# A change to a kernel

A Trainium2 kernel in raw Bass. Each change is traced through the code before it is run; then its result is given, and at the end why.

## The inputs

From the reference program:

~~~python
D_MODEL = 1024
BATCH = 1
SEQ = 1024
DEPTH = 1
POOL_WINDOWS = (2, 4, 8, 16)
POOL_GROUP = D_MODEL // 8
POOL_WIDTH = POOL_GROUP * len(POOL_WINDOWS)
N_HEADS = 8
HEAD_DIM = 64
ATTN_WIDTH = N_HEADS * HEAD_DIM
KV_LATENT = 128
IDX_HEADS = 8
IDX_DIM = 64
TOPK_MAX = 256
Q_BLOCK = 128
D_FF = 4 * D_MODEL
NUM_BUCKETS = 32
MAX_DISTANCE = 128
MAX_EXACT = NUM_BUCKETS // 2
ALPHA = (2 * DEPTH) ** 0.25
BETA = (8 * DEPTH) ** -0.25
LN_EPS = 1e-5
MIX_WIDTH = POOL_WIDTH + ATTN_WIDTH
SPLIT_SIZES = (POOL_WIDTH, ATTN_WIDTH, KV_LATENT, IDX_HEADS * IDX_DIM, IDX_DIM, IDX_HEADS)
D_IN = sum(SPLIT_SIZES)
SPLIT_POINTS = tuple(int(v) for v in np.cumsum(SPLIT_SIZES)[:-1])
kernel_name = "hymba_pool_dsa_deepnorm_trunk"
_drawn_inputs = setup_inputs
def setup_inputs(seed: int = 0) -> dict:
    key = jax.random.key(seed)
    ks = jax.random.split(key, 20)
    def nrm(k, shape, scale):
        return jax.random.normal(k, shape, jnp.float32) * scale
    L = DEPTH
    return {
        "x": nrm(ks[0], (BATCH, SEQ, D_MODEL), 1.0),
        "emb_ln_g": 1.0 + nrm(ks[1], (D_MODEL,), 0.02),
        "emb_ln_b": nrm(ks[2], (D_MODEL,), 0.02),
        "rel_bias": nrm(ks[3], (NUM_BUCKETS, N_HEADS), 0.5),
        "w_in": nrm(ks[4], (L, D_MODEL, D_IN), D_MODEL ** -0.5),
        "pool_w": nrm(ks[5], (L, len(POOL_WINDOWS), POOL_GROUP, POOL_GROUP), POOL_GROUP ** -0.5),
        "pool_scale": 1.0 + nrm(ks[6], (L, POOL_WIDTH), 0.02),
        "kv_norm_g": 1.0 + nrm(ks[7], (L, KV_LATENT), 0.02),
        "w_uk": nrm(ks[8], (L, KV_LATENT, N_HEADS, HEAD_DIM), KV_LATENT ** -0.5),
        "w_uv": nrm(ks[9], (L, KV_LATENT, N_HEADS, HEAD_DIM), KV_LATENT ** -0.5 * BETA),
        "w_o": nrm(ks[10], (L, MIX_WIDTH, D_MODEL), MIX_WIDTH ** -0.5 * BETA),
        "ln1_g": 1.0 + nrm(ks[11], (L, D_MODEL), 0.02),
        "ln1_b": nrm(ks[12], (L, D_MODEL), 0.02),
        "w_up": nrm(ks[13], (L, D_MODEL, D_FF), D_MODEL ** -0.5),
        "w_down": nrm(ks[14], (L, D_FF, D_MODEL), D_FF ** -0.5 * BETA),
        "ln2_g": 1.0 + nrm(ks[15], (L, D_MODEL), 0.02),
        "ln2_b": nrm(ks[16], (L, D_MODEL), 0.02),
    }
def setup_inputs(seed=0):
    import zlib
    import numpy as np
    out = dict(_drawn_inputs(seed))
    spreads = {}
    factors = {'emb_ln_b': 2.691,
     'rel_bias': 6.246,
     'pool_scale': 8.0,
     'kv_norm_g': 8.0,
     'ln1_g': 2.713,
     'ln1_b': 2.799,
     'ln2_g': 2.853,
     'ln2_b': 2.857}
    for name, (base, spread) in spreads.items():
        noise = np.random.default_rng([zlib.crc32(name.encode()), seed]).standard_normal(out[name].shape)
        drawn = base * np.exp(spread * noise) if base else spread * noise
        out[name] = __import__('jax').numpy.asarray(drawn.astype(out[name].dtype))
    for name, factor in factors.items():
        out[name] = (out[name] * factor).astype(out[name].dtype)
    return out
~~~

## The kernel

This version passes the check below. Parts that the changes do not touch are left out, as marked.

~~~python
from contextlib import ExitStack
import numpy as np
import concourse.bass as bass
from concourse import mybir
F32 = mybir.dt.float32
F32R = mybir.dt.float32r
ALU = mybir.AluOpType
ACT = mybir.ActivationFunctionType
P = 128
S = 1024
D = 1024
KT = D // P
CHUNK = 512
CB = CHUNK // P
NB = S // P
HEADS = 8
HD = 64
# ... lines 18 to 28 left out
NEAR = 2 * P
FWIN = NEAR + P
# ... lines 31 to 45 left out
    return hot
def chunk_uses(c):
# ... lines 48 to 54 stand in the diff
        out = []
        for step in range(32 * c, 32 * c + 32 + 5):
            out += attention_step(c, step)
        return out
    names = ["vecs"] + [("xT", 0, k) for k in range(KT)] + chunk_uses(0)
    names += [("near", n) for n in range(4)] + [("ql", 0, h) for h in range(HEADS)]
# ... lines 61 to 67 stand in the diff
    return names
def block_head(m):
    c, r = divmod(m, 32)
    pair, r = divmod(r, 2 * HEADS)
    return CB * c + 2 * pair + r % 2, r // 2
def attention_step(c, step):
    lo, hi = 32 * c, 32 * c + 32
    out = []
    if step % 2 == 1 and lo <= step - 3 < hi:
        out += [("pv", (step - 3) // 2)]
    if step < hi:
        out += [("tr", step, t) for t in range((block_head(step)[0] + 4) // 4)]
    if step % 4 == 2 and lo <= step - 6 < hi:
# ... lines 81 to 86 stand in the diff
    G = {name: k for k, name in enumerate(uses)}
    TR = {name: n + 1 for n, name in enumerate(name for name in uses if name[0] == "tr")}
    VALUES = {name: n + 1 for n, name in enumerate(name for name in uses if name[0] == "vv")}
    EV = {name: sum(1 for n in uses[:k + 1] if n[0] not in ("proj", "rT", "pv")) for name, k in G.items()}
# ... lines 91 to 97 left out
    with ExitStack() as ctx:
# ... lines 99 to 104 left out
        def bank(name):
            if name[0] == "x1T" and name[2] == 1:
                return g_bank[(G[name] - name[3] + 2 + name[3] % 2) % 4]
            return g_bank[G[name] % 4]
        arena_at = -(-nc.sbuf_base // 32) * 32
        sb("arena", [P, (arena_at - nc.sbuf_base + int(116.25 * KB)) // 4])
        def part(name, kb, shape, dt=F32):
            return nc.alloc_sbuf_tensor_at(name, shape, dt, offset=arena_at + int(kb * KB))
# ... lines 113 to 122 left out
        near_up = part("near_up", 32, [P, HEADS, NEAR])
        wuk_raw = part("wuk_raw", 32, [P, HEADS * HD])
        hots = part("hots", 34, [NBUCKET, FWIN])
        bias_row = part("bias_row", 35.5, [HEADS, FWIN])
# ... lines 127 to 141 left out
        gains = part("gains", 104.25, [P, 2, D])
        latT = part("latT", 112.25, [P, S])
        v_part = [part(f"v_part{n}", kb, [P, D], F32R) for n, kb in enumerate((72, 76, 104.25, 108.25, 112.25))]
# ... lines 145 to 154 left out
        lat_val = part("lat_val", 78.25, [P, CB, LAT])
        val = part("val", 80.25, [P, 2, CHUNK])
# ... lines 157 to 162 stand in the diff
        emb_rows_g = part("emb_rows_g", 88.25, [P, 2, D])
        emb_stage = part("emb_stage", 96.25, [P, 2, D])
        rows = sb("rows", [P, CB, D])
# ... lines 166 to 173 left out
        wuv_hi = sb("wuv_hi", [P, HEADS * HD], F32R)
        wuv_lo = sb("wuv_lo", [P, HEADS * HD], F32R)
# ... lines 176 to 189 left out
        csum = sb("csum", [P, NB])
        crstd = sb("crstd", [P, NB])
        top8 = sb("top8", [P, 2, 8])
        neg_max = sb("neg_max", [P, 2])
        exp_sum = sb("exp_sum", [P, 2, 4])
        exp_rec = sb("exp_rec", [P, 2, 4])
# ... lines 196 to 203 stand in the diff
        def other_half(v):
            return other0[:, v // 2 % 2, :] if v < 16 else qT[:, 0, v // 2 % 2 * 2 * P:v // 2 % 2 * 2 * P + 2 * P]
# ... lines 206 to 216 left out
        x_in = [sem(f"x_in{b}") for b in range(NB)]
# ... lines 218 to 222 left out
        rows_in = sem("rows_in")
        spilled = sem("spilled")
        bias_out = sem("bias_out")
        bias_in = sem("bias_in")
        stored = sem("stored")
        g_full = sem("g_full")
        g_evac = sem("g_evac")
        bias_row_ready = sem("bias_row_ready")
# ... lines 231 to 239 left out
        xhat_ready = sem("xhat_ready")
        proj_full = sem("proj_full")
        emb_rows = sem("emb_rows")
# ... lines 243 to 250 left out
        iq_lo_ready = sem("iq_lo_ready")
# ... lines 252 to 265 left out
        wuv_lo_ready = sem("wuv_lo_ready")
        v_lo_ready = sem("v_lo_ready")
        cells_zero = sem("cells_zero")
        pv_full = sem("pv_full")
# ... lines 270 to 275 left out
        latT_hi_ready = sem("latT_hi_ready")
# ... lines 277 to 293 left out
        wo_added = sem("wo_added")
        y_added = sem("y_added")
# ... lines 296 to 302 stand in the diff
        U = {name: n for n, name in enumerate(units)}
        dve_lo = [n for n in units if n in (("ik", 0), ("c", 0), ("iq", 0, 0), ("iq", 0, 1), ("iq", 0, 2), ("iq", 0, 3))
                  or n[:2] == ("mlp", 1) or n[:3] == ("wo", 1, 1)]
        pool_lo = [n for n in units if n not in dve_lo]
        LO = {name: (lo_dve, n + 1) for n, name in enumerate(dve_lo)}
        LO.update({name: (lo_pool, n + 1) for n, name in enumerate(pool_lo)})
# ... lines 309 to 324 left out
        def wait_unit_done(eng, c, g, j, past=0):
            if j < GT:
                eng.wait_ge(g_full, g * GT + (past * GT + EV[("mlp", c, 0)] + j))
# ... lines 328 to 333 left out
        def wait_product(eng, name):
            if name[0] == "mlp":
                wait_unit_done(eng, name[1], name[2] // GUNITS, name[2] % GUNITS)
            elif name[0] != "wo":
                eng.wait_ge(g_full, EV[name])
# ... lines 339 to 342 left out
        def split_lo(eng, name, sem_lo, at=None):
            n = U[name]
            eng.wait_ge(hi_ready, n + 1 if at is None else at)
            eng.tensor_tensor(parts_of(name, lo_tile(name)), parts_of(name, wring[n % 4]),
                              parts_of(name, hi_tile(name)).bitcast(F32), ALU.subtract).then_inc(sem_lo, 1)
# ... lines 348 to 352 left out
        def _(sp):
# ... lines 354 to 396 left out
            def load_stage(b):
                sp.wait_ge(spilled, 16 * (NB + max(b - 1, 0)))
                sp.dma_start(emb_stage[:, b % 2, :], spilld[CB + b]).then_inc(stage_in, 16)
            def store_stage(b):
                sp.wait_ge(emb_rows, CB + b + 1)
                sp.dma_start(spilld[CB + b], emb_stage[:, b % 2, :]).then_inc(spilled, 16)
            def load_mlp_unit(c, g, j):
                first = U[("mlp", c, 0)]
                sem_lo, lo_base = LO[("mlp", c, 0)]
# ... lines 406 to 415 left out
            def store(b):
                sp.wait_ge(out_rows, b + 1)
                sp.dma_start(outd[b], rows[:, b, :]).then_inc(stored, 16)
            def load_units(names):
                for name in names:
                    load_unit(name)
            for b in range(CB):
                sp.dma_start(rows[:, b, :], xd[b]).then_inc(x_in[b], 16)
# ... lines 424 to 428 left out
            load_unit(units[1])
            load_unit(units[2])
            load_unit(units[3])
            sp.dma_start(wuk_raw[:, :], w_uk.rearrange("o c h d -> (o c) (h d)")).then_inc(late_in, 16)
            sp.dma_start(relb[:, :], rel_bias).then_inc(late_in, 16)
            sp.dma_start(hots[:, :], buckets).then_inc(late_in, 16)
# ... lines 435 to 455 stand in the diff
            sp.wait_ge(spilled, 16 * NB)
            sp.wait_ge(g_full, EV[("xT", 1, KT - 1)])
# ... lines 458 to 464 stand in the diff
            load_units(units[U[("wo", 1, 0, 0)]:U[("wo", 1, 1, 0)]])
            sp.wait_ge(spilled, 16 * (NB + CB))
            sp.wait_ge(masked, 64)
            for b in range(CB):
                sp.dma_start(score[:, b, :], spilld[CB + b]).then_inc(rows_in, 16)
            sp.wait_ge(pv_full, 32)
# ... lines 471 to 473 left out
            for n, (b, at) in enumerate(LAST_ROWS):
                sp.wait_ge(out_rows, CB + n + 1)
                sp.dma_start(outd[CB + b][:, at], score[:, b, at]).then_inc(stored, 16)
            sp.wait_ge(stored, 16 * (NB + 1))
        def pooling(eng, c, link):
            for g, w in enumerate(WINDOWS):
                u = uT[:, g % 2, :]
                eng.wait_ge(g_evac, EV[("u", c, g)])
# ... lines 482 to 491 left out
                if g >= 2:
                    eng.wait_ge(g_full, EV[("po", c, g - 2)])
# ... lines 494 to 497 left out
                at = w - 1 if c == 0 else 0
# ... lines 499 to 502 left out
        def x_lo(eng, what, c, sem_lo, affine=None):
            for k in range(KT):
                if affine and k % 2:
                    gain, bias = affine
                    eng.wait_ge(g_evac, EV[(what, c, k)])
                    eng.tensor_scalar(val[:, k % 2, :], bank((what, c, k))[:, :], gain[:, k:k + 1], bias[:, k:k + 1],
                                      ALU.mult, ALU.add).then_inc(val_ready, 1)
                    eng.wait_ge(val_ready, (0 if what == "xT" else 4 + 4 * c) + k // 2 + 1)
                eng.wait_ge(g_evac, EV[(what, c, k)])
                eng.tensor_tensor(xlo[:, k, :], val[:, k % 2, :], xhi[:, k, :].bitcast(F32), ALU.subtract).then_inc(sem_lo, 1)
# ... lines 513 to 532 left out
        def keys_queries_lo(eng, c, link, between=None):
            eng.wait_ge(g_evac, EV[("ik", c)])
            at = slice(c * CHUNK, (c + 1) * CHUNK)
# ... lines 536 to 549 left out
        def mlp_lo(eng, c, g, last, before=None):
# ... lines 551 to 563 left out
        def _(pool):
# ... lines 565 to 578 left out
            for i in range(2):
                pool.memset(score[:, i, 0:CHUNK], 0.0).then_inc(const_steps, 1)
# ... lines 581 to 586 left out
            def link(ins):
                steps[0] += 1
                ins.then_inc(pool_steps, 1)
                pool.wait_ge(pool_steps, steps[0])
            def inverse_std(l, blocks=range(CB)):
                eps = EPS / ALPHA ** 2 if l in (LN2_0, LN2_1) else EPS
                for b in blocks:
                    n = 4 * l + b
                    pool.wait_ge(stats_ready, n + 1)
                    pool.tensor_scalar(rstd[:, n:n + 1], mean_var[:, n, 1:2], eps, None, ALU.add).then_inc(var_eps, 1)
                    pool.wait_ge(var_eps, n + 1)
                    pool.tensor_tensor(rstd[:, n:n + 1], rstd[:, n:n + 1], power[:, :], ALU.pow).then_inc(rstd_ready, 1)
            def latents_inverse_rms(c):
                at = slice(CB * c, CB * c + CB)
                pool.wait_ge(csum_ready, CB * c + CB)
                link(pool.tensor_scalar(crstd[:, at], csum[:, at], 1.0 / LAT, EPS, ALU.mult, ALU.add))
                pool.tensor_tensor(crstd[:, at], crstd[:, at], power[:, :].to_broadcast([P, CB]), ALU.pow)\
                    .then_inc(crstd_ready, 1)
# ... lines 605 to 610 left out
            def spread_reciprocals(w):
                if w >= 2:
                    pool.wait_ge(rec_full, w - 1)
                if w == 8:
                    pool.wait_ge(g_evac, EV[("ql", 1, 3)])
                pool.wait_ge(rec_ready, w + 1)
                pool.tensor_copy(rec_rows(w).rearrange("p (e h d) -> p e h d", e=2, h=2),
# ... lines 618 to 624 stand in the diff
                            pool.memset(pair_slot(tiles, 16 * c + v)[:, k, 0, :].bitcast(F32), 0.0).then_inc(cells_zero, 1)
                for m in range(32 * c, 32 * c + 32):
                    i, h = block_head(m)
                    length = (i + 1) * P
                    near = min(NEAR, length)
# ... lines 630 to 633 left out
                    if h == 0 and length > NEAR:
                        pool.tensor_copy(mask[:, m % 2, 0:length - NEAR], score[:, i % CB, 0:length - NEAR])
                    pool.tensor_tensor(mask[:, m % 2, length - near:length], score[:, i % CB, length - near:length],
                                       near_bias[:, h, NEAR - near:NEAR], ALU.add).then_inc(mask_full, 1)
# ... lines 638 to 651 stand in the diff
                row = emb_stage[:, b % 2, :]
                link(pool.tensor_tensor(row, row, emb_rows_g[:, 0, :], ALU.mult))
                pool.tensor_tensor(row, row, emb_rows_g[:, 1, :], ALU.add).then_inc(emb_rows, 1)
            def add_y(c, g, nh):
                pool.wait_ge(g_full, EV[("x1T", c, 1, KT // 2 - 1)])
                for b in range(CB):
                    pool.wait_ge(y_evac, g * 8 + (8 * GROUPS * c + 4 * nh + b + 1 + CB))
                    piece = rows_of(c)[:, b, nh * 512:nh * 512 + 512]
                    pool.tensor_tensor(piece, piece, y_stage[:, b, :], ALU.add).then_inc(y_added, 1)
            def lo(*names):
# ... lines 662 to 671 stand in the diff
            lo(("q", 0, 3))
            inverse_std(EMB1, [2, 3])
            diagonals((2, 3))
            lo(("ik", 1), ("c", 1))
            x_lo(pool, "xT", 1, x_lo_pool)
            lo(("iq", 1, 0), ("iq", 1, 1))
            def ahead(p):
                if p == 1:
                    latents_inverse_rms(1)
                unit = units[U[("iq", 1, p)] + 2]
                lo(unit)
# ... lines 683 to 692 stand in the diff
            inverse_std(LN1_0)
            def add_at(c, g):
# ... lines 695 to 717 left out
        def _(dve):
# ... lines 719 to 727 left out
            def normalize(l, c):
                for b in range(CB + 1):
# ... lines 730 to 732 left out
                    if b > 0:
                        n = 4 * l + b - 1
                        dve.wait_ge(rstd_ready, n + 1)
                        nc.vector.tensor_scalar(rows[:, b - 1, :], rows[:, b - 1, :], mean_var[:, n, 0:1], rstd[:, n:n + 1],
                                                ALU.subtract, ALU.mult).then_inc(xhat_ready, 1)
# ... lines 738 to 770 left out
            def select_pair():
# ... lines 772 to 787 left out
                nc.vector.tensor_scalar(s, w[0], TAKEN, NEG, ALU.is_equal, ALU.mult).then_inc(mask_ready, 1)
# ... lines 789 to 814 left out
            def mask_logits(m):
# ... lines 816 to 819 left out
                if m >= 2:
                    i2 = block_head(m - 2)[0]
                    dve.wait_ge(g_full, EV[("tr", m - 2, (i2 + 4) // 4 - 1)])
# ... lines 823 to 825 left out
            def probabilities_lo(m):
                i = block_head(m)[0]
                for t in range((i + 4) // 4):
                    name = ("tr", m, t)
                    n = min(4, i + 1 - 4 * t)
                    at = slice(4 * t, 4 * t + n)
                    dve.wait_ge(g_evac, EV[name])
                    nc.vector.tensor_tensor(pair_slot(probs_lo, m // 2)[:, at, m % 2, :],
                                            bank(name)[:, 0:n * P].rearrange("p (k q) -> p k q", k=n),
                                            pair_slot(probs_hi, m // 2)[:, at, m % 2, :].bitcast(F32),
# ... lines 836 to 843 stand in the diff
                dve.wait_ge(g_evac, EV[name])
                nc.vector.scalar_tensor_tensor(out=qlat_lo[:, h, :], in0=bank(name)[:, :], scalar=HD ** -0.5,
                                               in1=qlat_hi[:, h, :].bitcast(F32), op0=ALU.mult, op1=ALU.subtract)\
                    .then_inc(qlat_lo_ready, 1)
# ... lines 848 to 854 stand in the diff
                name = ("pv", v)
                main, other = halves(v)
                dve.wait_ge(pv_full, v + 1)
                nc.vector.tensor_copy(other_half(v)[main, :], bank(name)[other, 0:2 * P]).then_inc(pv_other, 1)
                dve.wait_ge(pv_other, v + 1)
                nc.vector.tensor_tensor(att_outT[main, v // 2 % 4, pair_tokens(v)], bank(name)[main, 0:2 * P], other_half(v)[main, :],
                                        ALU.add).then_inc(folded, 1)
# ... lines 862 to 864 left out
            def scale_heads(w):
# ... lines 866 to 868 left out
                nc.vector.tensor_tensor(a, a, bank(("rT", w))[:, 0:2 * P], ALU.mult).then_inc(heads_normed, 1)
            def attention(c):
# ... lines 871 to 879 stand in the diff
                        fold((step - 4) // 2)
                    if step % 4 == 1 and 32 * c <= step - 5 < 32 * c + 32:
                        reciprocals((step - 5) // 4)
                    if step % 4 == 3 and 32 * c <= step - 7 < 32 * c + 32:
                        scale_heads((step - 7) // 4)
                    if step == 32 * c + 34:
                        mix_lo(c, 0)
            def mix_lo(c, n):
                raw, hi_part, lo_part = ((pool_out[c], pool_hi, pool_lo_part), (att_outT, att_hi, att_lo))[n]
# ... lines 889 to 892 left out
            def x1_norm(c, l, b):
# ... lines 894 to 897 left out
                chain(nc.vector.scalar_tensor_tensor(out=y, in0=y, scalar=mean_var[:, n, 0:1], in1=gains[:, 0, :],
                                                     op0=ALU.subtract, op1=ALU.mult))
                dve.wait_ge(rstd_ready, n + 1)
                nc.vector.scalar_tensor_tensor(out=y, in0=y, scalar=rstd[:, n:n + 1], in1=gains[:, 1, :],
# ... lines 902 to 908 stand in the diff
                        dve.wait_ge(proj_full, n + 1)
                        piece = rows_of(c)[:, b, nh * 512:nh * 512 + 512]
                        nc.vector.scalar_tensor_tensor(out=piece, in0=piece, scalar=ALPHA, in1=bank(("proj", c, nh, b))[:, :],
                                                       op0=ALU.mult, op1=ALU.add).then_inc(wo_added, 1)
# ... lines 913 to 947 left out
            def add_last(nh, b):
                piece = score[:, b, nh * 512:nh * 512 + 512]
                nc.vector.scalar_tensor_tensor(out=piece, in0=wide[b // 2][:, (b % 2) * 512:(b % 2) * 512 + 512],
                                               scalar=1.0 / ALPHA, in1=piece, op0=ALU.mult, op1=ALU.add).then_inc(y_evac, 1)
# ... lines 952 to 954 left out
            for step in normalize(EMB0, 0):
                pass
            split_lo(dve, ("ik", 0), lo_dve)
            x_lo(dve, "xT", 0, x_lo_dve, (emb_g, emb_b))
# ... lines 959 to 964 stand in the diff
                if n < 4:
# ... lines 966 to 978 stand in the diff
            for d in range(32, 48):
                add_score(d)
            for i in range(CB, NB):
                select(i)
            latents_lo(1)
# ... lines 984 to 1002 left out
        def _(act):
            def full(name):
                act.wait_ge(g_full, EV[name])
            def copy_out(name, out_ap, in_ap, func=ACT.Copy, **kw):
                full(name)
                nc.scalar.activation(out_ap, in_ap, func, **kw).then_inc(g_evac, 1)
            def transposed(c, what, g, b, sem_lo, lo_before):
                for k in range(KT):
# ... lines 1011 to 1014 left out
                    elif c == 1:
                        act.wait_ge(iq_lo_ready, 4)
# ... lines 1017 to 1019 left out
                    nc.scalar.activation(xhi[:, k, :], bank(name)[:, :], ACT.Identity, **affine).then_inc(g_evac, 1)
            def hi(name):
# ... lines 1022 to 1033 left out
                nc.scalar.activation(parts_of(name, hi_tile(name)), parts_of(name, wring[n % 4]), ACT.Copy).then_inc(hi_ready, 1)
# ... lines 1035 to 1037 left out
            def keys_queries(c):
                hi_after(("ik", c))
                ps = bank(("ik", c))
                at = slice(c * CHUNK, (c + 1) * CHUNK)
                full(("ik", c))
                act.wait_ge(x_lo_pool if c else x_lo_dve, KT)
                nc.scalar.activation(val[0:KEYW, 0, :], ps[0:KEYW, :], ACT.Copy)
                nc.scalar.activation(key_hi[0:HD, at], ps[0:HD, :], ACT.Copy)
                nc.scalar.activation(key_hi[HD:P, at], ps[0:HD, :], ACT.Copy).then_inc(g_evac, 1)
                hi_after(("c", c))
                copy_out(("c", c), val[:, 1, :], bank(("c", c))[:, :])
                if c == 0:
                    copy_out("wuk", wukT[:, :, :], bank("wuk")[:, :].rearrange("p (k c) -> p k c", k=4))
                    copy_out("bias", bias_row[:, :], bank("bias")[0:HEADS, 0:FWIN])
                    act.wait_ge(g_evac, EV["bias"])
                    act.sem_inc(bias_row_ready, 1)
                    act.wait_ge(late_in, 16 * 5)
                    nc.scalar.activation(wuv_hi[:, :], wuv_raw[:, :], ACT.Copy).then_inc(wuv_hi_ready, 1)
                for p in range(4):
# ... lines 1057 to 1062 left out
                    if p >= 2:
                        act.wait_ge(iq_lo_ready, 4 * c + p - 1)
# ... lines 1065 to 1067 left out
                    nc.scalar.activation(iq2[HD:P, 2 * p + 1, :], ps[HD:P, :], ACT.Copy, scale=HD ** -0.5).then_inc(g_evac, 1)
                    if p == 0:
# ... lines 1070 to 1072 left out
                        act.wait_ge(g_evac, EV[("cR", c)])
# ... lines 1074 to 1076 left out
                    if p == 2:
                        act.wait_ge(crstd_ready, c + 1)
                        act.wait_ge(csum_ready, CB * c + CB)
                        for b in range(CB):
# ... lines 1081 to 1086 stand in the diff
                if n >= 2:
                    act.wait_ge(score_added, n - 1)
                nc.scalar.activation(relu_sb[:, n % 2, 0:(i + 1) * P], wide[n % 2][:, 0:(i + 1) * P], ACT.Relu)\
                    .then_inc(relu_ready, 1)
            def products(c):
# ... lines 1092 to 1097 stand in the diff
                    hi_after(name)
                    if name[0] == "q":
                        copy_out(name, qT[:, n, :], bank(name)[:, :])
# ... lines 1101 to 1107 left out
                    unit += 1
            def latent_queries(c, heads=range(HEADS)):
# ... lines 1110 to 1116 stand in the diff
                act.wait_ge(masked, m + 1)
                p = logit[:, m % 2, 0:(i + 1) * P]
                nc.scalar.activation(p, p, ACT.Exp, scale=-1.0, bias=neg_max[:, m % 2:m % 2 + 1],
                                     accum_out=exp_sum[:, m // 4 % 2, m % 4:m % 4 + 1]).then_inc(exp_ready, 1)
# ... lines 1121 to 1128 stand in the diff
                    for name in attention_step(c, step):
                        ps = bank(name)
                        if name[0] == "tr":
# ... lines 1132 to 1134 left out
                            if m % 2 == 0 and m >= 4:
                                act.wait_ge(pv_full, m // 2 - 1)
# ... lines 1137 to 1142 left out
            def mix_hi(c, n):
# ... lines 1144 to 1147 left out
                else:
                    act.wait_ge(g_evac, EV[("tr", 32 * c + 31, c)])
                for k in range(4):
                    nc.scalar.activation(part[:, k, :], raw[:, k, :], ACT.Copy).then_inc(mix_hi_ready, 1)
            def x1_hi(c, half, pieces):
                for kp in pieces:
                    name = ("x1T", c, half, kp)
                    full(name)
                    nc.scalar.activation(x1_at(xhi, half, kp), x1_bank(name), ACT.Copy).then_inc(g_evac, 1)
# ... lines 1157 to 1168 left out
            def mlp(c, g, last, past=0, dotted=False):
                base, evacs, first = G[("mlp", c, 0)], EV[("mlp", c, 0)] + GT * past, U[("mlp", c, 0)] + GUNITS * past
                for j in range(GUNITS):
# ... lines 1172 to 1177 left out
                    if j >= GT and u == 3 and not (c == 1 and last):
                        for b in range(CB):
# ... lines 1180 to 1182 left out
                            nc.scalar.activation(y_stage[:, b, :], wide[b // 2][:, (b % 2) * 512:(b % 2) * 512 + 512],
                                                 ACT.Copy, scale=1.0 / ALPHA).then_inc(y_evac, 1)
# ... lines 1185 to 1195 left out
                    if j < GT:
                        act.wait_ge(h_lo_ready[c], g * GT + (past * GT + j + 1))
                        nc.scalar.activation(relu_h[:, j % 2, :], g_bank[(base + j) % 4][:, :], ACT.Relu).then_inc(g_evac, 1)
                        act.wait_ge(g_evac, g * GT + (evacs + j))
# ... lines 1200 to 1209 left out
            act.wait_ge(g_evac, EV["vecs"])
# ... lines 1211 to 1215 left out
            for n in range(4):
                copy_out(("near", n), near_bias[:, 2 * n:2 * n + 2, :],
                         bank(("near", n))[:, :].rearrange("p (h n) -> p h n", h=2))
            act.wait_ge(score_added, 16)
            latent_queries(0)
# ... lines 1221 to 1228 stand in the diff
            mlp_groups(0)
            latent_queries(1)
            act.wait_ge(y_added, CB + 8 * GROUPS)
            act.wait_ge(spilled, 16 * (NB + CB))
# ... lines 1233 to 1236 left out
        def _(pe):
            def free(name):
                if G[name] >= 4:
# ... lines 1240 to 1249 left out
                    else:
                        pe.wait_ge(g_evac, EV[before])
# ... lines 1252 to 1261 left out
            def transposes(name, parts):
# ... lines 1263 to 1269 left out
                last.then_inc(g_full, 1)
# ... lines 1271 to 1273 left out
            def evacuated(name):
                pe.wait_ge(g_evac, EV[name])
# ... lines 1276 to 1293 left out
            def three_passes(out_ap, w_hi, w_lo, m_hi, m_lo, first, last):
                nc.tensor.matmul(out_ap, w_hi, m_hi, start=first, stop=False)
                nc.tensor.matmul(out_ap, w_hi, m_lo, start=False, stop=False)
                return nc.tensor.matmul(out_ap, w_lo, m_hi, start=False, stop=last)
# ... lines 1298 to 1307 left out
            def project(name, x_parts=None):
# ... lines 1309 to 1311 left out
                column_products(bank(name)[0:m, :], R[name] % 2, x_parts).then_inc(g_full, 1)
            def keys_queries(c):
                project(("ik", c), ("xT", c))
                project(("c", c))
                if c == 0:
# ... lines 1317 to 1319 left out
                    nc.tensor.matmul(bank("bias")[0:HEADS, 0:FWIN], relb[:, :], hots[:, :], start=True, stop=True).then_inc(g_full, 1)
# ... lines 1321 to 1326 left out
                last.then_inc(g_full, 1)
# ... lines 1328 to 1335 left out
            def dot(n):
                i, h = dot_of(n)
                if n in (0, 16):
                    pe.wait_ge(key_lo_ready, n // 16 + 1)
                    pe.wait_ge(iq_lo_ready, 4 * (n // 16) + 4)
# ... lines 1341 to 1349 left out
            def latent_queries(c, heads=range(HEADS)):
                evacuated(("q", c, 3))
                for h in heads:
# ... lines 1353 to 1355 left out
                    nc.tensor.matmul(bank(name)[:, :], wukT[half, h // 2, :], qT[half, h // 2, :],
                                     start=True, stop=True).then_inc(g_full, 1)
# ... lines 1358 to 1363 stand in the diff
                        free(name)
                        nc.tensor.matmul(bank(name)[:, :], poolw[:, g, :], pooledT[:, g % 2, :],
                                         start=True, stop=True).then_inc(g_full, 1)
                        continue
# ... lines 1368 to 1371 left out
                    unit += 1
# ... lines 1373 to 1382 stand in the diff
                if m >= 32:
# ... lines 1384 to 1387 left out
                at = slice(i % CB * P, i % CB * P + P)
# ... lines 1389 to 1397 left out
            def attention(c):
                lo, hi = 32 * c, 32 * c + 32
# ... lines 1400 to 1402 left out
                else:
                    pe.wait_ge(relu_ready, 48)
# ... lines 1405 to 1412 stand in the diff
                        logits(step + 2)
                    for name in attention_step(c, step):
# ... lines 1415 to 1419 left out
                        elif name[0] == "pv":
                            v = name[1]
                            i, h = block_head(2 * v + 1)
                            pe.wait_ge(probs_lo_ready, TR[("tr", 2 * v + 1, (i + 4) // 4 - 1)])
# ... lines 1424 to 1430 stand in the diff
                                                            start=k == 0 and tiles is probs_hi,
                                                            stop=k == i and tiles is probs_lo)
                            last.then_inc(pv_full, 1)
# ... lines 1434 to 1440 left out
            def output_projection(c):
                pe.wait_ge(masked, 32 * c + 32)
                for nh, u, b in projection_steps():
                    name = ("wo", c, nh, u)
                    if b == 0:
                        pe.wait_ge(*LO[name])
# ... lines 1447 to 1449 left out
                    at = slice(b * P, b * P + P)
# ... lines 1451 to 1472 left out
            def first_units(c, half):
                for j in range(2):
                    name = ("mlp", c, j)
                    pe.wait_ge(*LO[name])
                    out = bank(name)[:, half * 2 * P:half * 2 * P + 2 * P]
                    h, l = k_columns(whi[R[name] % 2]), k_columns(wlo[R[name] % 2])
                    at = slice(half * 2 * P, half * 2 * P + 2 * P)
# ... lines 1480 to 1487 left out
            def down_products(c, g, nh, b, u, slot_hi, slot_lo):
                h, l = k_pairs(slot_hi), k_pairs(slot_lo)
                acc = wide[b // 2][:, (b % 2) * 512:(b % 2) * 512 + 512]
                at = slice(b * P, b * P + P)
# ... lines 1492 to 1575 left out
    args.append(nc.dram_tensor("bias_rows", (HEADS, FWIN), F32).ap())
# ... lines 1577 to 1580 left out
~~~

## The check

Each version is built for the chip and then run in the instruction-level simulator with its race detector on. The run must end, and the outputs must be finite and agree with the reference within bounds. A version can fail by a data race, a semaphore race, a deadlock, NaN or inf, wrong values, a read of memory that it has not written, or a refusal by the build. The simulator fills memory that was never written with NaN and refuses most reads of bytes that still belong to an earlier tile.

## Change 1, to the kernel above

~~~diff
--- before.py
+++ after.py
@@ -48,7 +48,7 @@
     uses = [("ik", c), ("c", c)] + (["wuk", "bias"] if c == 0 else []) + [("iq", c, 0), ("iw", c), ("cR", c)] + [("iq", c, p) for p in (1, 2, 3)] + [("cT", c)]
     return uses + tokens_queries(c)
 def tokens_queries(c):
-    order = ("u0 u1 u2 po0 u3 po1 q0 po2 q1 po3 q2 q3", "q0 q1 q2 u0 u1 u2 po0 u3 po1 q3 po2 po3")[c]
+    order = ("u0 u1 vv0 u2 vv1 po0 u3 vv2 po1 q0 vv3 po2 q1 po3 q2 q3", "q0 q1 q2 u0 u1 u2 po0 u3 po1 q3 po2 po3")[c]
     return [(name[:-1], c, int(name[-1])) for name in order.split()]
 def psum_uses():
     def attention(c):
@@ -61,7 +61,7 @@
     names += [("xT", 1, k) for k in range(KT)] + chunk_uses(1)
     for c in range(2):
         names += [("ql", 1, h) for h in range(HEADS)] if c else []
-        names += [("vv", c, k) for k in ((0, 1, 2, 3), (2, 3, 4, 5, 6, 7))[c]]
+        names += [("vv", 1, k) for k in range(2, NB)] if c else []
         names += attention(c) + [("proj", c, nh, b) for nh in range(2) for b in range(CB)]
         names += [("x1T", c, half, kp) for half in range(2) for kp in range(KT // 2)]
         names += [("mlp", c, n) for n in range(GROUPS * GT)]
@@ -81,6 +81,7 @@
         out += [("rT", (step - 6) // 4)]
     return out
 LAST_STEP = 32 + 5
+LAST_UNIT = ("q", 1, 3)
 def layer(nc, x, emb_ln_g, emb_ln_b, rel_bias, w_in, pool_w, pool_scale, kv_norm_g, w_uk, w_uv, w_o,
           ln1_g, ln1_b, w_up, w_down, ln2_g, ln2_b, buckets, spill, bias_rows, out):
     uses = psum_uses()
@@ -157,6 +158,8 @@
         latT_hi = part("latT_hi", 80.25, [P, S], F32R)
         work = part("work", 84.25, [P, S])
         latT_lo = part("latT_lo", 84.25, [P, S], F32R)
+        latT0_hi = part("latT0_hi", 84.25, [P, CHUNK], F32R)
+        latT0_lo = part("latT0_lo", 86.25, [P, CHUNK], F32R)
         pool_out0 = part("pool_out0", 88.25, [P, 4, CHUNK])
         key_hi = part("key_hi", 96.25, [P, S], F32R)
         key_lo = part("key_lo", 100.25, [P, S], F32R)
@@ -196,8 +199,9 @@
         def pair_slot(tiles, v):
             return tiles[0][:, CB * (v % 2):CB * (v % 2) + CB, :, :] if v < 16 else tiles[v % 2][:, :, :, :]
         v_tiles = v_keep + v_part + [whi[1]]
-        def v_pairs(k):
-            return v_tiles[k][:, :].rearrange("p (a b d) -> p a b d", a=4, b=4)
+        def v_pairs(c, k):
+            tile = v_part[k] if c == 0 and k >= 2 else v_tiles[k]
+            return tile[:, :].rearrange("p (a b d) -> p a b d", a=4, b=4)
         def halves(v):
             e = block_head(2 * v)[1] % 2
             return slice(e * HD, e * HD + HD), slice(HD - e * HD, 2 * HD - e * HD)
@@ -296,7 +300,7 @@
         units = []
         for c in range(2):
             units += [("ik", c), ("c", c)] + [("iq", c, p) for p in range(4)]
-            units += [name for name in tokens_queries(c) if name[0] != "po"]
+            units += [name for name in tokens_queries(c) if name[0] in ("u", "q")]
         for c in range(2):
             units += [("wo", c, nh, u) for nh in range(2) for u in range(4)]
             units += [("mlp", c, j) for j in range(GROUPS * GUNITS)]
@@ -435,21 +439,22 @@
             sp.dma_start(wuv_raw[:, :], w_uv.rearrange("o c h d -> (o c) (h d)")).then_inc(late_in, 16)
             sp.dma_start(poolw[:, :, :], pool_w.rearrange("o g c d -> c (o g) d")).then_inc(late_in, 16)
             load_gains(emb_ln_g.rearrange("(o d) -> o d", o=1), emb_ln_b.rearrange("(o d) -> o d", o=1))
-            load_units(units[4:7])
+            load_units(units[4:8])
+            sp.wait_ge(bias_row_ready, 1)
+            sp.dma_start(bias_rows, bias_row[:, :]).then_inc(bias_out, 16)
             for b in range(CB):
-                sp.wait_ge(xhat_ready, b + 1)
+                load_units(units[8 + b:9 + b])
+                if b == 1:
+                    sp.wait_ge(bias_out, 16)
+                    sp.wait_ge(wuv_lo_ready, 1)
+                    sp.dma_start(near_up[:, :, :], bass.AP(tensor=bias_rows.tensor, offset=0,
+                                                           ap=[[1, P], [FWIN, HEADS], [1, NEAR]])).then_inc(bias_in, 16)
+                sp.wait_ge(emb_rows, b + 1)
                 sp.dma_start(spilld[b], rows[:, b, :]).then_inc(spilled, 16)
             sp.wait_ge(spilled, 16 * CB)
-            sp.wait_ge(g_full, EV[("xT", 0, KT - 1)])
             for b in range(CB):
                 sp.dma_start(rows[:, b, :], xd[CB + b]).then_inc(x_in[CB + b], 16)
-            sp.wait_ge(bias_row_ready, 1)
-            sp.dma_start(bias_rows, bias_row[:, :]).then_inc(bias_out, 16)
-            sp.wait_ge(bias_out, 16)
-            sp.wait_ge(wuv_lo_ready, 1)
-            sp.dma_start(near_up[:, :, :], bass.AP(tensor=bias_rows.tensor, offset=0, ap=[[1, P], [FWIN, HEADS], [1, NEAR]])
-                         ).then_inc(bias_in, 16)
-            load_units(units[7:U[("iq", 1, 3)]])
+            load_units(units[12:U[("iq", 1, 3)]])
             for b in range(CB):
                 sp.wait_ge(xhat_ready, CB + b + 1)
                 sp.dma_start(spilld[CB + b], rows[:, b, :]).then_inc(spilled, 16)
@@ -458,7 +463,7 @@
             for b in range(CB):
                 sp.dma_start(rows[:, b, :], spilld[b]).then_inc(rows_in, 16)
             load_units(units[U[("iq", 1, 3)]:U[("wo", 0, 1, 0)]])
-            sp.wait_ge(emb_rows, CB)
+            sp.wait_ge(pv_full, 16)
             load_gains(ln1_g, ln1_b)
             load_units(units[U[("wo", 0, 1, 0)]:U[("mlp", 0, 0)]])
             load_mlp(0)
@@ -618,7 +623,7 @@
                                  exp_rec[:, w % 2, :].rearrange("p (h e) -> p e h", h=2).unsqueeze(3).to_broadcast([P, 2, 2, HD]))\
                     .then_inc(rec_spread, 1)
             def head_masks(c):
-                pool.wait_ge(g_full, EV[("po", 1, 3)])
+                pool.wait_ge(g_full, EV[LAST_UNIT])
                 for v in range(2):
                     for k in (CB * c + 1, CB * c + 3):
                         for tiles in (probs_hi, probs_lo):
@@ -638,14 +643,11 @@
                     if m % 4 == 3 and m - 7 >= 32 * c:
                         spread_reciprocals((m - 7) // 4)
                 spread_reciprocals(8 * c + 7)
-            def emb_gains():
+            def emb_gains(b):
                 pool.wait_ge(gains_in, 32)
-                for b in range(CB):
-                    pool.wait_ge(rows_in, 16 * (b + 1))
-                    link(pool.tensor_tensor(rows[:, b, :], rows[:, b, :], gains[:, 0, :], ALU.mult))
-                    yield b
-                    pool.tensor_tensor(rows[:, b, :], rows[:, b, :], gains[:, 1, :], ALU.add).then_inc(emb_rows, 1)
-                    yield b
+                pool.wait_ge(g_full, EV[("xT", 0, KT - 1)])
+                link(pool.tensor_tensor(rows[:, b, :], rows[:, b, :], gains[:, 0, :], ALU.mult))
+                pool.tensor_tensor(rows[:, b, :], rows[:, b, :], gains[:, 1, :], ALU.add).then_inc(emb_rows, 1)
             def staged_gains(b):
                 pool.wait_ge(emb_gain_in, 32)
                 pool.wait_ge(stage_in, 16 * (b + 1))
@@ -662,10 +664,16 @@
                 for name in names:
                     split_lo(pool, name, lo_pool)
             inverse_std(EMB0)
+            pool.wait_ge(*LO[("iq", 0, 1)])
+            emb_gains(0)
+            emb_gains(1)
+            latents_inverse_rms(0)
             pool.wait_ge(wuv_hi_ready, 1)
             pool.tensor_tensor(wuv_lo[:, :], wuv_raw[:, :], wuv_hi[:, :].bitcast(F32), ALU.subtract).then_inc(wuv_lo_ready, 1)
-            latents_inverse_rms(0)
-            lo(*units[U[("u", 0, 0)]:U[("q", 0, 2)]])
+            emb_gains(2)
+            lo(("u", 0, 0))
+            emb_gains(3)
+            lo(*units[U[("u", 0, 0)] + 1:U[("q", 0, 2)]])
             inverse_std(EMB1, [0])
             lo(("q", 0, 2))
             inverse_std(EMB1, [1])
@@ -683,10 +691,7 @@
                 pool.wait_ge(*LO[unit])
             pool.wait_ge(*LO[("iq", 1, 1)])
             keys_queries_lo(pool, 1, link, ahead)
-            gained = emb_gains()
-            for name in units[U[("iq", 1, 3)] + 3:U[("wo", 0, 0, 2)]]:
-                lo(name)
-                next(gained)
+            lo(*units[U[("iq", 1, 3)] + 3:U[("wo", 0, 0, 2)]])
             head_masks(0)
             lo(*units[U[("wo", 0, 0, 2)]:U[("mlp", 0, 0)]])
             lo(("mlp", 0, 0), ("mlp", 0, 1))
@@ -836,8 +841,9 @@
                                             ALU.subtract).then_inc(probs_lo_ready, 1)
             def latents_lo(c):
                 at = slice(0, CHUNK * (c + 1))
+                hi_part, lo_part = ((latT0_hi, latT0_lo), (latT_hi, latT_lo))[c]
                 dve.wait_ge(latT_hi_ready, c + 1)
-                nc.vector.tensor_tensor(latT_lo[:, at], latT[:, at], latT_hi[:, at].bitcast(F32), ALU.subtract)\
+                nc.vector.tensor_tensor(lo_part[:, :], latT[:, at], hi_part[:, :].bitcast(F32), ALU.subtract)\
                     .then_inc(latT_lo_ready, 1)
             def latent_query_lo(h):
                 name = ("ql", 1, h)
@@ -848,7 +854,7 @@
             def values_lo(c, k):
                 name = ("vv", c, k)
                 dve.wait_ge(g_evac, EV[name])
-                v = v_pairs(k)
+                v = v_pairs(c, k)
                 nc.vector.tensor_tensor(v[:, :, 1:3, :], bank(name)[:, :].rearrange("p (a e d) -> p a e d", a=4, e=2),
                                         v[:, :, 0:4:3, :].bitcast(F32), ALU.subtract).then_inc(v_lo_ready, 1)
             def fold(v):
@@ -871,9 +877,9 @@
                 for step in range(32 * c, 32 * c + 32 + 5):
                     if step < 32 * c + 32:
                         mask_logits(step)
-                    if step == 32 * c:
-                        for k in ((0, 1, 2, 3), (2, 3, 4, 5, 6, 7))[c]:
-                            values_lo(c, k)
+                    if c and step == 32:
+                        for k in range(2, NB):
+                            values_lo(1, k)
                     if 32 * c + 2 <= step < 32 * c + 34:
                         probabilities_lo(step - 2)
                     if step % 2 == 0 and 32 * c <= step - 4 < 32 * c + 32:
@@ -902,7 +908,8 @@
                                                op0=ALU.mult, op1=ALU.add).then_inc(x1_rows, 1)
             def add_residual(c, l):
                 dve.wait_ge(rows_in, 16 * CB * (c + 1))
-                dve.wait_ge(emb_rows, CB * (c + 1))
+                if c:
+                    dve.wait_ge(emb_rows, 2 * CB)
                 for nh, u, b in projection_steps():
                     n = 8 * c + 4 * nh + b
                     if u == 3:
@@ -959,6 +966,7 @@
             split_lo(dve, ("c", 0), lo_dve)
             split_lo(dve, ("iq", 0, 0), lo_dve)
             keys_queries_lo(dve, 0, chain, lambda p: split_lo(dve, dve_lo[3 + p], lo_dve) if p < 3 else None)
+            latents_lo(0)
             pooled = pooling(dve, 0, chain)
             normalized = normalize(EMB1, 1)
             for n in range(8):
@@ -966,13 +974,15 @@
                     next(pooled)
                 add_score(2 * n)
                 add_score(2 * n + 1)
+                if 1 <= n <= 4:
+                    values_lo(0, n - 1)
                 if n >= 3:
                     next(normalized)
+            dve.wait_ge(g_full, EV[("vv", 0, 3)])
             select_pair()
             for g in pooling(dve, 1, chain):
                 pass
             dve.wait_ge(masks01_ready, 2)
-            latents_lo(0)
             attention(0)
             mix_lo(0, 1)
             add_residual(0, LN1_0)
@@ -1081,6 +1091,9 @@
                             at_b = crstd[:, CB * c + b:CB * c + b + 1]
                             nc.scalar.activation(lat_val[:, b, :], craw[:, b, :], ACT.Copy, scale=at_b).then_inc(lat_ready, 1)
                 copy_out(("cT", c), latT[:, c * CHUNK:(c + 1) * CHUNK], bank(("cT", c))[:, :], scale=kv_g)
+                if c == 0:
+                    act.wait_ge(g_evac, EV[("cT", 0)])
+                    nc.scalar.activation(latT0_hi[:, :], latT[:, 0:CHUNK], ACT.Copy).then_inc(latT_hi_ready, 1)
             def relu_dots(n):
                 i = dot_of(n)[0]
                 act.wait_ge(dots_full, n + 1)
@@ -1092,6 +1105,10 @@
                 unit = 0
                 for name in tokens_queries(c):
                     n = name[2]
+                    if name[0] == "vv":
+                        act.wait_ge(emb_rows, CB)
+                        values_hi(0, n)
+                        continue
                     if name[0] == "po":
                         copy_out(name, pool_out[c][:, n, :], bank(name)[:, :], scale=pscale[:, n:n + 1])
                         continue
@@ -1110,7 +1127,7 @@
                 for h in heads:
                     copy_out(("ql", c, h), (qlat_hi if c else qlatT)[:, h, :], bank(("ql", c, h))[:, :], scale=HD ** -0.5)
             def values_hi(c, k):
-                copy_out(("vv", c, k), v_pairs(k)[:, :, 0:4:3, :],
+                copy_out(("vv", c, k), v_pairs(c, k)[:, :, 0:4:3, :],
                          bank(("vv", c, k))[:, :].rearrange("p (a e d) -> p a e d", a=4, e=2))
             def exps(m):
                 i = block_head(m)[0]
@@ -1121,8 +1138,8 @@
             def attention(c):
                 lo, hi = 32 * c, 32 * c + 32
                 exps(lo)
-                for k in ((0, 1, 2, 3), (2, 3, 4, 5, 6, 7))[c]:
-                    values_hi(c, k)
+                for k in range(2, NB) if c else ():
+                    values_hi(1, k)
                 for step in range(lo, lo + LAST_STEP):
                     if step + 1 < hi:
                         exps(step + 1)
@@ -1221,8 +1238,6 @@
             transposed(1, "xT", emb_g, emb_b, x_lo_pool, 0)
             keys_queries(1)
             products(1)
-            act.wait_ge(iq_lo_ready, 2 * CB)
-            nc.scalar.activation(latT_hi[:, 0:CHUNK], latT[:, 0:CHUNK], ACT.Copy).then_inc(latT_hi_ready, 1)
             attention(0)
             output_projection(0)
             nc.scalar.activation(latT_hi[:, :], latT[:, :], ACT.Copy).then_inc(latT_hi_ready, 1)
@@ -1358,6 +1373,9 @@
             def products(c):
                 unit = 0
                 for name in tokens_queries(c):
+                    if name[0] == "vv":
+                        values(0, name[2])
+                        continue
                     if name[0] == "po":
                         g = name[2]
                         pe.wait_ge(pooled_ready, 4 * c + g + 1)
@@ -1373,10 +1391,11 @@
             def values(c, k):
                 name = ("vv", c, k)
                 at = slice(k * P, k * P + P)
+                hi_part, lo_part = ((latT0_hi, latT0_lo), (latT_hi, latT_lo))[c]
                 pe.wait_ge(wuv_lo_ready, 1)
                 pe.wait_ge(latT_lo_ready, c + 1)
                 free(name)
-                three_passes(bank(name)[:, :], latT_hi[:, at], latT_lo[:, at], wuv_hi[:, :], wuv_lo[:, :], True, True)\
+                three_passes(bank(name)[:, :], hi_part[:, at], lo_part[:, at], wuv_hi[:, :], wuv_lo[:, :], True, True)\
                     .then_inc(g_full, 1)
             def logits(m):
                 i, h = block_head(m)
@@ -1405,8 +1424,8 @@
                     pe.wait_ge(latT_lo_ready, 2)
                 logits(lo)
                 logits(lo + 1)
-                for k in ((0, 1, 2, 3), (2, 3, 4, 5, 6, 7))[c]:
-                    values(c, k)
+                for k in range(2, NB) if c else ():
+                    values(1, k)
                 pe.wait_ge(cells_zero, 8 * c + 8)
                 for step in range(lo, lo + LAST_STEP):
                     if step + 2 < hi:
@@ -1424,7 +1443,7 @@
                             pe.wait_ge(v_lo_ready, VALUES[("vv", c, (3, 5)[c] if i < 6 else 7)])
                             free(name)
                             for k in range(i + 1):
-                                v_both = v_pairs(k)[:, h // 2, 2 * (h % 2):2 * (h % 2) + 2, :].rearrange("p b d -> p (b d)")
+                                v_both = v_pairs(c, k)[:, h // 2, 2 * (h % 2):2 * (h % 2) + 2, :].rearrange("p b d -> p (b d)")
                                 for tiles in (probs_hi, probs_lo):
                                     last = nc.tensor.matmul(bank(name)[:, 0:2 * P], v_both,
                                                             pair_slot(tiles, v)[:, k, :, :].rearrange("p h q -> p (h q)"),
~~~

### Trace

Step 1. Hunks in order.
- `tokens_queries(0)`: vv0..vv3 interleaved. `psum_uses`: the vv names of chunk 0 leave attention(0).
- `LAST_UNIT = ("q",1,3)`, used by `head_masks`.
- `latT0_hi` at 84.25 KB and `latT0_lo` at 86.25 KB, over `work`.
- `v_pairs(c, k)`: chunk 0 with k = 2, 3 uses `v_part[2]`, `v_part[3]`.
- `units` keeps only u and q.
- SP: units 4..11, bias DMAs and spills are reordered, and spills wait on `emb_rows`. `load_gains(ln1…)` waits on `pv_full` 16.
- Pool: `emb_gains(b)` moves early, before the spill.
- DVE: `latents_lo(0)` and `values_lo(0, …)` move early, a wait precedes `select_pair`, and `add_residual(0)` drops the `emb_rows` wait.
- ACT and PE: values move into products, and latT0 parts are used.

Step 2. PSUM counts. Chunk 0 order is u0 u1 vv0 u2 vv1 po0 u3 vv2 po1 q0 vv3 po2 q1 po3 q2 q3, relative indices 0..15. Both PE and ACT iterate `tokens_queries(c)`, so `g_full` and `g_evac` follow `EV`. Four names moved from before attention(0) to here, so names between shift by 4, which is 0 mod 4, and attention(0) keeps its `G`. The fixed bank formula for x1T is therefore unchanged. `VALUES` gives vv(0,3) the value 4, the value the PV wait uses for chunk 0 (`(3, 5)[c]`).

Step 3. Could the DVE and PE lock each other? Bank reuse by four: u3 (6) follows vv0, po1 (8) follows vv1, po2 (11) follows vv2, q2 (14) follows vv3. Each must wait for DVE `values_lo`; the middle of `free` is left out.
- n=0: pool g0, scores 0 and 1.
- n=1: pool g1, scores 2 and 3, vv0.
- n=2: pool g2 needs u2 evacuated and po0 full, index 5. po0 needs only u1's bank. Then scores 4, 5 and vv1.
- n=3: pool g3 needs u3 evacuated (vv0 finished at n=1) and po1 full (vv1 finished at n=2). Then scores 6, 7, vv2 and the first `next(normalized)`.
- n=4: scores 8, 9. vv3 (10) reuses u3's bank, which ACT has emptied. `values_lo(0,3)` precedes q2.
No trip waits on a later trip of the DVE.

Step 4. SP and Pool. Units are ik 0, c 1, iq 2..5, u 6..9, q 10..13. `load_units(units[4:8])` reaches unit 7, whose ring slot held iq(0,1). The DVE splits it in `between` at p=0, and `LO[("iq",0,1)]` is 4 there. Pool then runs `emb_gains(0)`, `emb_gains(1)`, latents, `wuv_lo`, `emb_gains(2)`, `lo(u0)`, `emb_gains(3)`, `lo(u1)`.
SP b=0: unit 8 needs iq2, then `emb_rows` 1. b=1: unit 9 needs iq3, then `bias_out` and `wuv_lo_ready`, and Pool owes SP nothing for those. b=2: unit 10 needs lo(u0), which follows `emb_gains(2)`. b=3: unit 11 needs lo(u1), after all gains. Pool waits for none of these four late loads up to that point, because u0 and u1 are units 6 and 7. `wuv_hi_ready` needs `late_in` 80, whose five DMAs precede. The loop closes without a cycle.

Step 5. ACT at vv0 executes `act.wait_ge(emb_rows, CB)`. That needs Pool past `lo(("u",0,0))`, which needs hi of u0. u0's and u1's products already need their hi parts before vv0 in ACT's order, so the wait is met.

Step 6. Normalisation of chunk 1. x rows arrive after `spilled` 64, behind emb_rows 4 and unit 11. At n=4 the DVE needs rstd of block 0. Pool first does lo(u1..q1), and q1 is unit 11, already loaded. Its hi slot needs u3's product, done by n=3. Pool's lo(q2) follows `inverse_std(EMB1,[0])`, whose stats come at n=3, and q2 is wanted only at n=6.

Step 7. Are rows correct when spilled? `emb_gains` waits for `gains_in` 32 and `g_full` at xT(0,7), so the transposes have read the unscaled rows. The DMA waits for `emb_rows` b+1, raised by the final add; `link` separates multiply from add. The reload therefore brings rows already carrying gain and bias, and `add_residual(0)` needs only `rows_in` 64. Chunk 1 still waits for `2 * CB`.

Step 8. `gains` covers 104.25..112.25. `v_part[2]` is 104.25..108.25 and `v_part[3]` is 108.25..112.25. ACT's first value write follows emb_rows 4, so every gain read is complete. The next writer, `load_gains(ln1_g, ln1_b)`, waits for `pv_full` 16, all sixteen PV groups of chunk 0. Does that starve attention(0)? The wo(0,0,*) units are loaded before the wait, and wo(0,1,*) belongs to the later output projection. Pool's wo lo work comes after `head_masks(0)`, so nothing there is starved. latT at 112.25 is not touched. Reader and writer agree, since both use `v_pairs(c, k)`; in chunk 1, k=0 and 1 come from `v_keep` and 2..7 are rewritten. The address of `v_keep` is left out.

Step 9. latT0. ACT copies cT, waits `g_evac`, and writes `latT0_hi`. The DVE waits `latT_hi_ready` 1 and subtracts 512 columns into `latT0_lo`. PE waits `latT_lo_ready` 1 and slices up to 512 for k=3. `work` shares 84.25..88.25: before `select_pair` the DVE waits `g_full` at vv(0,3), which follows the last PE read. Whether a scratch use of `work` occurs in the hidden pooling lines cannot be seen. Chunk 1 rewrites the full `latT_hi` from latT, so no stale half is used. The removed `iq_lo_ready` 8 wait guarded val under latT_hi for the early write that is now gone. ScalarE and VectorE operands here are SBUF fp32-sized, and at most one tensor input is PSUM, as the Trainium skill's PSUM page requires.

Step 10. near_up spans 32..40 KB over wuk_raw, hots and bias_row. `bias_row_ready` follows evacuation of wuk and bias; `bias_out` 16 and `wuv_lo_ready` still precede the write. The DMA page requires the full count of 16 before a dependent DMA, and that is kept.

Step 11. `head_masks` now waits for q(1,3), while po(1,2) and po(1,3) may be pending. A memset of probability cells could touch pooledT only if they overlap. The tile addresses are left out. q(1,3) is the last projection reading xhi, xlo and the weight ring, so the name fits operands of that kind. ACT and DVE write probabilities only after products(1) and pooling(1) on their own queues. This remains the least visible place.

Step 12. No printed line gives a certain fault. The riskiest new access is the early value write into the gains area, closed by `act.wait_ge(emb_rows, CB)` on one side and `sp.wait_ge(pv_full, 16)` on the other. The residual risk is the weakened head-mask wait and the unseen placement of `v_keep` and pooling scratch. The forecast is a pass.

Verdict before the run: it passes the check (chance of passing: 77 in 100).

### Result

The version passed the check. It also gave the right result on a Trainium2 chip.

## Why change 1 passed

A near version deadlocked:

~~~text
DeadlockException: Deadlock detected!
simulate(): machine quiescent with 33 timeline(s) still parked — deadlock:
  core 0 I-2049: parked on SemWait { wait: SyncWait { sync_type: semaphore, id: 122, ant_name: Some("g_evac"), wait_mode: sem_ge_imm, wait_value: Some(158), wait_reg: None }, receive_overhead_ns: 7 }
  core 0 I-239: parked on SemWait { wait: SyncWait { sync_type: semaphore, id: 163, ant_name: Some("pv_full"), wait_mode: sem_ge_imm, wait_value: Some(16), wait_reg: None }, receive_overhead_ns: 0 }
[cut]
~~~

From that version to this one:

~~~diff
--- before.py
+++ after.py
@@ -878,5 +878,5 @@
                     if step < 32 * c + 32:
                         mask_logits(step)
-                    if step == 32:
+                    if c and step == 32:
                         for k in range(2, NB):
                             values_lo(1, k)
~~~

The closest break is in the DVE's `attention(c)`. Its loop is `range(32 * c, 32 * c + 32 + 5)`, so chunk 0 runs steps 0 to 36 and also meets step 32. The line `if c and step == 32:` keeps `values_lo(1, k)` out of chunk 0.

The near version has only `if step == 32:`. In chunk 0 the DVE then waits for `EV[("vv", 1, 2)]`. Counting `psum_uses` gives 77 names through chunk 1's products, 32 `tr`, 8 `x1T`, the chunk 0 `mlp` names, 8 `ql` and this one: 126 plus `GROUPS * GT`. With 32 tiles (4096/128, a product whose factors are not printed) that is the message's 158. I-2049 is thus likely the DVE.

That evacuation comes after attention(0), which cannot finish. `probabilities_lo(30)` and `(31)` stand behind the wait, so the PV group 15 never starts and `pv_full` stays below 16. I-239, likely SP's `sp.wait_ge(pv_full, 16)`, is a victim.

The rule comes from the code: an engine's program must not wait for an increment that depends on its own later instructions. The early values are kept safe by `act.wait_ge(emb_rows, CB)` and the two-buffer choice in `v_pairs(c, k)`. The stated chip run was right; the near version on a chip is not run.

The trace in hindsight. The forecast was right. Steps 3 and 4, the cycle checks on banks, units and Pool, carried it, with Step 8 for the gains area. No step tested the step-32 guard, which the near run shows to matter.

Step 4, "Pool owes SP nothing for those", is false: Pool raises `wuv_lo_ready`, after `emb_gains(0)` and `emb_gains(1)`; no cycle follows.

Step 6, "q2 is wanted only at n=6", is false if `normalize` yields once per block: block 1 is normalised at n=5, and its `inverse_std(EMB1, [1])` follows `lo(("q", 0, 2))`.

Step 8, "Pool's wo lo work comes after `head_masks(0)`", is false for two units: the slice that ends at `U[("wo", 0, 0, 2)]` splits wo(0,0,0) and wo(0,0,1) before `head_masks(0)`. Both are loaded before SP's `pv_full` wait, so nothing is starved.

Steps 3, 6, 8, 9 and 11 leaned on left-out lines (`free`, the `hi` slots, `v_keep`, pooling scratch, the probability tiles). The pass settles those doubts for the simulator.

To carry over. When per-chunk work inside a shared step loop is narrowed to one chunk, compare its step constant with both chunks' full ranges, drain steps included, and check that no chunk reaches a wait on a later chunk's product.
